# Hymba layer step: prompt attention, gated mixing, paged decode, output projection

A Trainium2 kernel in Tile, and a series of changes to it. Each change is traced through the code, then its result is given.

The first phase normalises 16 prompt tiles, transposes them into split hi and lo copies in `hT`, and runs eight weight units over them with three matmuls per product, storing queries, keys, values and gates in DRAM tiles. The second phase walks eight heads: `maxima` finds row shifts ahead of time, `values` does the softmax and value products, and the remaining projections fill the gaps on the tensor engine. The sample's decode over cached pages and the output projection are woven in by generators. The tensor engine runs in the order in which the code issues its work, where `later` and `pump` place deferred steps by an estimated clock. Tiles share slots by tag (`s8` 16, `s4` 11, `t2` 10), and the framework adds the waits for every data dependency and every slot.

## The inputs

The reference program's inputs, by name, type and shape:

~~~text
x_prompt: float32 [1, 2048, 1024]
x_sample: float32 [8, 1, 1024]
cache_k: float32 [1, 40, 128, 8, 64]
cache_v: float32 [1, 40, 128, 8, 64]
cache_logf: float32 [1, 40, 128, 8]
page_table: int32 [8, 4]
g_norm: float32 [1, 1024]
w_in: float32 [1, 1024, 3592]
b_f: float32 [1, 8]
g_q: float32 [1, 64]
g_k: float32 [1, 64]
g_v: float32 [1, 512]
w_s: float32 [1, 4, 128, 128]
b_s: float32 [1, 4, 128]
w_out: float32 [1, 1024, 1024]
~~~

## The kernel

This version passes the check below. Parts that the changes do not touch are left out, as marked.

~~~python
from contextlib import ExitStack
from itertools import chain
import concourse.bass as bass
import concourse.tile as tile
from concourse import bass_utils, mybir
from concourse.masks import make_identity
from concourse._compat import with_exitstack
F32 = mybir.dt.float32
F32R = mybir.dt.float32r
BF16 = mybir.dt.bfloat16
I32 = mybir.dt.int32
AF = mybir.ActivationFunctionType
ALU = mybir.AluOpType
AX = mybir.AxisListType
PSUM = bass.MemoryType.PSUM
DRAM = bass.MemoryType.DRAM
P = 128
SEQ = 2048
D = 1024
KT = D // P
NT = SEQ // P
NH = 8
HD = 64
NG = 4
EPS = 1e-6
SCALE = HD ** -0.5
BIG = 1e30
DB = 8
NPG = 4
D_IN = 3592
OQ, OK, OV, OF = 0, 512, 1024, 1536
OZA, OU, OGV, OZC = 1544, 2056, 2568, 3080
NCP = 2
FILL = 0.41
FILL7 = 0.42
LAG = 6400.0
AVB = 8
WK = 10
FGAP = 1500.0
NSC = 2
NTP = 3
NAV = 2
QCS = (0, 1, 2, 3)
DSUM = 4
AHEAD = 0.6
QLEAD = 3
PRE = 1.2
DEC = (3300, 15000, 26000, 14000)
DSTART = 2
OAHEAD = 2
KORDER = (4, 5, 6, 7, 0, 1, 2, 3)
WOENG = ('act',)
OFIRST = 1
PAIRS = (14,)
KSTART = 8
PACE = 800.0
SSTART = 10000.0
NBET = 2
GLAG = 2500.0
RLAG = 2800.0
LAG2 = [0.0] * 14 + [1500.0, 6000.0]
TLAG = 1300.0
TLAG0 = 1300.0
ACLAG = 5000.0
@with_exitstack
def hymba_step(ctx, tc, x_prompt, x_sample, cache_k, cache_v, cache_logf, page_table, g_norm, w_in,
               b_f, g_q, g_k, g_v, w_s, b_s, w_out,
               y_prompt, y_sample, k_prompt, v_prompt, logf_prompt,
               k_sample, v_sample, logf_sample, gv_sample):
    nc = tc.nc
    n_phys = cache_k.shape[1]
    x = x_prompt[0]
    xs = x_sample.rearrange("b s d -> (b s) d")
    w = w_in[0]
    wo = w_out[0]
    y = y_prompt[0]
    ys = y_sample.rearrange("b s d -> (b s) d")
    k_out = k_prompt[0, 0].rearrange("s h d -> s (h d)")
    v_out = v_prompt[0, 0].rearrange("s h d -> s (h d)")
    lf_out = logf_prompt[0, 0]
    ks_out = k_sample[0].rearrange("b s h d -> (b s) (h d)")
    vs_out = v_sample[0].rearrange("b s h d -> (b s) (h d)")
    lfs_out = logf_sample[0].rearrange("b s h -> (b s) h")
    gvs_out = gv_sample[0].rearrange("b s g c -> (b s) (g c)")
    ck = cache_k[0].rearrange("n p h d -> n p (h d)")
    cv = cache_v[0].rearrange("n p h d -> n p (h d)")
    clf = cache_logf[0]
    const = ctx.enter_context(tc.tile_pool(name="const", bufs=1))
    big = ctx.enter_context(tc.tile_pool(name="big", bufs=16))
    med = ctx.enter_context(tc.tile_pool(name="med", bufs=11))
    wk = ctx.enter_context(tc.tile_pool(name="wk", bufs=WK))
    sm = ctx.enter_context(tc.tile_pool(name="sm", bufs=12))
    dr = ctx.enter_context(tc.tile_pool(name="dr", bufs=1, space=DRAM))
    cnt = [0]
    def tname(t):
        cnt[0] += 1
        return f"{t}_{cnt[0]}"
    def s8(dt=F32, t="s8"):
        return big.tile([P, 2048], dt, tag="s8", name=tname(t))
    def s4(dt=F32, t="s4"):
        return med.tile([P, D], dt, tag="s4", name=tname(t))
    def raw2():
        return med.tile([P, 512], F32, tag="raw", bufs=3, name=tname("raw"))
    def s2(dt=F32, t="s2"):
        return wk.tile([P, 512], dt, tag="t2", name=tname(t))
    def small(n):
        return sm.tile([P, 8], F32, tag="sm", name=tname("sm"))[:, :n]
    pool_of = {}
    def bank(tag, n=512):
        pool, bufs = pool_of[tag]
        return pool.tile([P, n], F32, tag=tag, bufs=bufs, name=tname(tag))
    class Pe:
        clock = 0.0
        waiting = []
        given = 0
        decode, side, steps = 1e12, 1e12, None
    def pe(ns):
        Pe.clock += ns
    def later(ns, fn):
        Pe.given += 1
        Pe.waiting.append((Pe.clock + ns, Pe.given, fn))
        Pe.waiting.sort(key=lambda w_: w_[:2])
    def pump(all_=False):
        while Pe.waiting and (all_ or Pe.waiting[0][0] <= Pe.clock):
            Pe.waiting.pop(0)[2]()
        if not all_ and Pe.clock >= Pe.side:
            m = next(mgen)
            mdone[0] += m
            Pe.side = Pe.clock + PACE if mdone[0] < AHEAD * MT else 1e12
        if not all_ and Pe.clock >= Pe.decode:
            Pe.decode = Pe.clock + (next(Pe.steps, None) or 1e12)
    def mm(out, lhsT, rhs, start, stop, ns):
        nc.tensor.matmul(out, lhsT, rhs, start=start, stop=stop)
        pe(ns)
    def transpose(out, in_, idn):
        nc.tensor.transpose(out, in_, idn)
        pe(109)
    ctx.enter_context(tc.manual_schedule(engines={mybir.EngineType.PE}))
    zero1 = const.tile([P, 1], F32, name="zero1")
    nc.vector.memset(zero1, 0.0)
    nc.scalar.activation(sm.tile([P, 8], F32, tag="sm", name="junk0")[:, :1], zero1, AF.Square, bias=zero1)
    ident = const.tile([P, P], F32, name="ident")
    make_identity(nc, ident)
    identb = const.tile([P, P], BF16, name="identb")
    nc.vector.tensor_copy(identb, ident)
    maskf = s2(t="maskf")[:, :P]
    nc.gpsimd.memset(maskf, 0.0)
    nc.gpsimd.affine_select(maskf, maskf, pattern=[[-1, P]], compare_op=ALU.is_ge, fill=BIG,
                            base=0, channel_multiplier=1)
    maskb = const.tile([P, 2, P], BF16, name="maskb")
# ... lines 151 to 156 left out
    mhalf = const.tile([P, 8], F32, name="mhalf")
    nc.gpsimd.memset(mhalf, -0.5)
    pt_sb = const.tile([1, DB * NPG], I32, name="pt_sb")
    gT = const.tile([P, KT], F32, name="gT")
    nc.scalar.dma_start(gT, g_norm[0].rearrange("(k p) -> p k", p=P), allow_slow_non_contiguous=True)
    gqk = const.tile([P, 2, HD], F32, name="gqk")
    bfb = const.tile([P, NH], F32, name="bfb")
    gvT = const.tile([P, NG], F32, name="gvT")
    bsb = const.tile([P, NG, P], F32, name="bsb")
    w00 = const.tile([DB, NG], F32, name="w00")
    fz_all = const.tile([P, NT, NH], F32, name="fz_all")
    last = const.tile([NH, 4], F32, name="last")
    wst = s4(F32R, "wst").rearrange("s (g t) -> s g t", g=NG)
    hTs = const.tile([P, KT, 40], F32R, name="hTs")
    qk_hi = dr.tile([2 * 512, SEQ], F32, name="qk_hi")
    qk_lo = dr.tile([2 * 512, SEQ], F32, name="qk_lo")
    v_st = dr.tile([NH, P, NT, HD], F32, name="v_st")
    mixT = dr.tile([512, SEQ], F32, name="mixT")
    mT = dr.tile([512, SEQ], F32, name="mT")
    zT = dr.tile([512, SEQ], F32, name="zT")
    aT = dr.tile([512, SEQ], F32, name="aT")
    kx = dr.tile([NH, 4, SEQ], F32, name="kx")
    rT = dr.tile([NH, SEQ], F32, name="rT")
    p_s = dr.tile([DB, D_IN], F32, name="p_s")
    q_s = dr.tile([DB, 512], F32, name="q_s")
    kept = dr.tile([P, 512], F32, name="kept")
    mrow = dr.tile([NH, 2, SEQ], F32, name="mrow")
    tiny = dr.tile([3, DB, NH], F32, name="tiny")
    def rstd_of(ss, n, rows, inv_n):
        r = small(n)[:rows]
        nc.gpsimd.tensor_scalar(r, ss, inv_n, EPS, op0=ALU.mult, op1=ALU.add)
        nc.gpsimd.tensor_tensor(r, r, mhalf[:rows, :n], op=ALU.pow)
        return r
    def split(hi, lo, src, eng):
        if eng == "act":
            nc.scalar.copy(hi, src)
        elif eng == "dve":
            nc.vector.tensor_copy(hi, src)
        else:
            nc.gpsimd.tensor_scalar(hi, src, 1.0, 0.0, op0=ALU.mult, op1=ALU.add)
        nc.vector.tensor_tensor(lo, src, hi.bitcast(F32), op=ALU.subtract)
    def split_weights(hi, lo, src, g, eng):
        if eng == "act":
            nc.scalar.activation(hi, src, AF.Copy, scale=g)
        else:
            nc.gpsimd.tensor_scalar(hi, src, g, 0.0, op0=ALU.mult, op1=ALU.add)
        nc.vector.scalar_tensor_tensor(lo, src, g, hi.bitcast(F32), op0=ALU.mult, op1=ALU.subtract)
# ... lines 204 to 224 left out
    def load_unit(segs, raws=None, between=None):
        n = sum(m for _, m in segs)
        out = []
        for k in range(KT):
            if k % 2 == 0:
                hi, lo = (s4(F32R, t)[:, :2 * n].rearrange("p (k f) -> p k f", k=2) for t in ("wh", "wl"))
            raw = (raws[k] if raws else raw2())[:, :n]
            c0 = 0
            for (o, m) in segs:
# ... lines 234 to 241 left out
    def norm_tile(xa, xv, rows=P):
        nc.sync.dma_start(xv, xa)
        junk = wk.tile([P, D], BF16, tag="t2", name=tname("junk"))[:rows]
        ss = small(1)[:rows]
        nc.scalar.activation(junk, xv, AF.Square, bias=zero1[:rows], accum_out=ss)
        r = rstd_of(ss, 1, rows, 1.0 / D)
        nc.vector.tensor_scalar(xv, xv, r, None, op0=ALU.mult)
        return xv
    xpair = {}
    def norm_prompt(i):
        if i < NT - 4:
            if i % 2 == 0:
                xpair[i // 2] = s8(t="xp")
            xv = xpair[i // 2][:, (i % 2) * D:(i % 2 + 1) * D]
        else:
            xv = s4(t="xt")
        return norm_tile(x[i * P:(i + 1) * P], xv)
# ... lines 259 to 272 left out
    def turn_sample(hv):
        pt = bank("tp")
        for k in range(KT):
            transpose(pt[:, k * DB:(k + 1) * DB], hv[:, k * P:(k + 1) * P], ident[:DB, :DB])
        p3 = pt[:, :KT * DB].rearrange("p (k t) -> p k t", k=KT)
        nc.vector.memset(hTs.bitcast(F32), 0.0)
        split(hTs[:, :, 0:DB], hTs[:, :, 32:32 + DB], p3, "act")
    def together(*gens):
        gens = list(gens)
        while gens:
            for g in list(gens):
                if next(g, None) is None:
                    gens.remove(g)
                else:
                    pump()
    def tok_products(unit, n, i):
        t = slice((i % 4) * P, (i % 4 + 1) * P)
        po = bank("acc")
        for k in range(KT):
            wh, wl = unit[k]
            hi, lo = (a[:, k % 4, t] for a in hT[i // 4][k // 4])
            mm(po[:, :n], hi, wh, k == 0, False, n * 0.422)
            mm(po[:, :n], hi, wl, False, False, n * 0.422)
            mm(po[:, :n], lo, wh, False, k == KT - 1, n * 0.422)
            yield 1
        return po
    def sample_products(unit, n, segs):
# ... lines 300 to 305 left out
        t = s2()
        nc.scalar.copy(t[:DB, :n], po[32:32 + DB, :n])
        nc.vector.tensor_tensor(t[:DB, :n], t[:DB, :n], po[:DB, :n], op=ALU.add)
        c0 = 0
# ... lines 310 to 312 left out
    def norm_factors(src, n, width, rows=P):
        sq = s2(t="sq")[:rows, :n * width]
        nc.scalar.activation(sq, src, AF.Square, bias=zero1[:rows])
        ss = small(n)[:rows]
        nc.vector.tensor_reduce(ss, sq.rearrange("p (n d) -> p n d", n=n), axis=AX.X, op=ALU.add)
        return rstd_of(ss, n, rows, 1.0 / width)
    def scaled(src, r, n, width, rows=P):
        o = s2(t="nrm")[:rows]
        ov = o[:, :n * width].rearrange("p (n d) -> p n d", n=n)
        nc.vector.tensor_tensor(ov, src.rearrange("p (n d) -> p n d", n=n),
                                r.unsqueeze(2).to_broadcast([rows, n, width]), op=ALU.mult)
        return o, ov
    def mul_g(ov, a, b, gap, width, rows=P):
        nc.vector.tensor_tensor(ov[:, a:b], ov[:, a:b], gap.unsqueeze(1).to_broadcast([rows, b - a, width]),
                                op=ALU.mult)
    def qkv_tile(u, unit, i):
        po = yield from tok_products(unit, 392 if u == 3 else 384, i)
        t0 = i * P
        hs = list(range(6 * u, 6 * u + 6))
        nq = len([h for h in hs if h < 8])
        nk = len([h for h in hs if 8 <= h < 16])
        nv = len([h for h in hs if h >= 16])
        m = nq + nk
        if m:
# ... lines 337 to 339 left out
            def scale():
# ... lines 341 to 343 left out
                if nk:
                    mul_g(ov, nq, m, gqk[:, 1], HD)
                    h0 = hs[nq] - 8
                    nc.sync.dma_start(k_out[t0:t0 + P, h0 * HD:(h0 + nk) * HD], o[:, nq * HD:m * HD])
                def turn():
                    pt = bank("tp")
                    for j in range(m // 2):
                        transpose(pt[:, j * P:(j + 1) * P], o[:, j * P:(j + 1) * P], ident)
                    hi, lo = s2(F32R, "qkh")[:, :cols], s2(F32R, "qkl")[:, :cols]
                    split(hi, lo, pt[:, :cols], "act")
                    for src, dst in ((hi, qk_hi), (lo, qk_lo)):
                        nc.sync.dma_start(dst[f0:f0 + cols, t0:t0 + P].rearrange("(j p) t -> p j t", p=P),
                                          src.rearrange("p (j t) -> p j t", t=P).bitcast(F32))
                later(LAG + LAG2[i] - RLAG, turn)
            later(RLAG, scale)
        if nv:
            c0 = m * HD
            h0 = hs[m] - 16
            vo = s2(t="vo")
            nc.scalar.copy(vo[:, :nv * HD], po[:, c0:c0 + nv * HD])
            nc.sync.dma_start(v_out[t0:t0 + P, h0 * HD:(h0 + nv) * HD], vo[:, :nv * HD])
            nc.sync.dma_start(v_st[h0:h0 + nv, :, i].rearrange("h p d -> p h d"),
                              vo[:, :nv * HD].rearrange("p (h d) -> p h d", d=HD))
        if u == 3:
            nc.vector.tensor_tensor(fz_all[:, i], po[:, 384:392], bfb, op=ALU.add)
    def gv_tile(unit, i):
        po = yield from tok_products(unit, 512, i)
        r = norm_factors(po, NG, P)
        hi, lo = s2(F32R, "gvh"), s2(F32R, "gvl")
        def scale():
            o, _ = scaled(po, r, NG, P)
            split(hi, lo, o, "act")
        def mix():
            mx = s2(t="mx")
            mx3 = mx.rearrange("c (g t) -> c g t", g=NG)
            for b in range(2):
                pm = bank("pm").rearrange("c (g t) -> c g t", g=2)
                for g2 in range(2):
                    g = 2 * b + g2
                    mm(pm[:, g2], hi[:, g * P:(g + 1) * P], wst[:, g], True, False, 109)
                    mm(pm[:, g2], lo[:, g * P:(g + 1) * P], wst[:, g], False, True, 109)
                for g2 in range(2):
                    g = 2 * b + g2
                    nc.vector.scalar_tensor_tensor(mx3[:, g], pm[:, g2, :P], gvT[:, g:g + 1], bsb[:, g],
                                                   op0=ALU.mult, op1=ALU.add)
                    nc.vector.scalar_tensor_tensor(mx3[:, g], pm[:, g2, P:], gvT[:, g:g + 1], mx3[:, g],
                                                   op0=ALU.mult, op1=ALU.add)
            nc.sync.dma_start(mixT[:, i * P:(i + 1) * P].rearrange("(g c) t -> c g t", c=P), mx3)
        later(RLAG, scale)
        later(LAG + LAG2[i], mix)
    def feat_steps(po, unit, f0, cp):
        for k in range(KT):
            wh, wl = unit[k]
            a, b = wh[:, f0:f0 + P], wl[:, f0:f0 + P]
            hi, lo = (t[:, k % 4] for t in hT[cp][k // 4])
            mm(po, a, hi, k == 0, False, 216)
            mm(po, a, lo, False, False, 216)
            mm(po, b, hi, False, k == KT - 1, 216)
            yield 648
    def twice_silu(po):
        th, sz = s2(t="th"), s2(t="sz")
        nc.scalar.activation(th, po, AF.Tanh, bias=zero1, scale=0.5)
        nc.vector.scalar_tensor_tensor(sz, th, 1.0, po, op0=ALU.add, op1=ALU.mult)
        return sz
    def cols_of(t, f, cp):
        return t[f * P:(f + 1) * P, cp * 512:(cp + 1) * 512]
    def u_steps(unit, f0, f, cp, tag, mx):
        nc.sync.dma_start(mx, cols_of(mixT, f, cp))
        po = bank(tag)
        yield from feat_steps(po, unit, f0, cp)
        nc.vector.scalar_tensor_tensor(mx, mx, 0.5, po, op0=ALU.mult, op1=ALU.mult)
    def zc_steps(unit, f0, f, cp, tag, mx):
        po = bank(tag)
        yield from feat_steps(po, unit, f0, cp)
        sz = twice_silu(po)
        nc.gpsimd.tensor_tensor(mx, mx, sz, op=ALU.mult)
        nc.sync.dma_start(cols_of(mT, f, cp), mx)
    def za_steps(unit, f0, f, cp, tag):
        po = bank(tag)
        yield from feat_steps(po, unit, f0, cp)
        nc.sync.dma_start(cols_of(zT, f, cp), twice_silu(po))
    def gates():
        ones8 = s2(t="ones8")[:NH]
        nc.vector.memset(ones8, 1.0)
        for r in range(2, 4):
            for b in range(4):
                nc.sync.dma_start(kx[:, r, b * 512:(b + 1) * 512], ones8)
        lf = s2(t="lf")[:, :NT * NH]
        lf3 = lf.rearrange("p (n h) -> p n h", h=NH)
        steps = log_sigmoid(lf, fz_all.rearrange("p n h -> p (n h)"), P, NT * NH, lambda n: s2(t="lsig")[:, :n])
        def step():
            if next(steps, 1) is None:
                later(GLAG, step)
            else:
                nc.sync.dma_start(lf_out.rearrange("(n p) h -> p n h", p=P), lf3, allow_slow_non_contiguous=True)
                later(3000, turn)
        def turn():
            for b in range(4):
                pt = bank("tp")
                for j in range(4):
                    transpose(pt[:NH, j * P:(j + 1) * P], lf3[:, 4 * b + j], ident)
                lT, cs = s2(t="lT")[:NH], s2(t="cs")[:NH]
                nc.scalar.copy(lT, pt[:NH])
                nc.vector.tensor_tensor_scan(cs, ones8, lT, 0.0 if b == 0 else last[:, b - 1:b],
                                             op0=ALU.mult, op1=ALU.add)
                nc.vector.tensor_copy(last[:, b:b + 1], cs[:, 511:512])
                ch, cl = s2(F32R, "ch")[:NH], s2(F32R, "cl")[:NH]
                split(ch, cl, cs, "act")
                for r, t in enumerate((ch, cl)):
                    nc.sync.dma_start(kx[:, r, b * 512:(b + 1) * 512], t.bitcast(F32))
        later(GLAG, step)
    B = DB
    BH = DB * NH
    am_s = dr.tile([B, D], F32, name="am_s")
    z_s = dr.tile([B, 512], F32, name="z_s")
    o_s = dr.tile([B, NPG, NH * 576], F32, name="o_s")
    def silu2(z):
        th = s2(t="th")[:B]
        nc.scalar.activation(th, z, AF.Tanh, bias=zero1[:B], scale=0.5)
        nc.vector.scalar_tensor_tensor(th, th, 1.0, z, op0=ALU.add, op1=ALU.mult)
        return th
    def from_ps(o, n=512):
        t = s2(t="ps")[:B, :n]
        nc.sync.dma_start(t, p_s[:, o:o + n])
        return t
    def decode_gate():
        gvp = from_ps(OGV)
# ... lines 471 to 515 left out
    def page_loads(b, gs, jobs):
        prev = dmas.pop(0)
        for g in gs:
            at = pt_sb[0:1, b * NPG + g:b * NPG + g + 1]
            with (tc.issue_after(prev.ins) if prev is not None else ExitStack()):
                reg = nc.sync.value_load(at, min_val=0, max_val=n_phys - 1)
            for src, dst in jobs:
                ins = nc.sync.dma_start(dst(g), src[bass.ds(reg, 1)].rearrange("o p f -> (o p) f"))
        dmas.append(ins)
    def gates_and_scores(t):
        return (t[:, i * NPG * BH:(i + 1) * NPG * BH].rearrange("p (n m) -> p n m", n=NPG) for i in range(2))
# ... lines 527 to 540 left out
    def decode_attention():
# ... lines 542 to 578 left out
        for b in range(B):
            hs = slice(b * NH, (b + 1) * NH)
            vb = s8(t="vb").rearrange("p (g f) -> p g f", g=NPG)
            page_loads(b, range(NPG), [(cv, lambda g: vb[:, g])])
            def summed(b=b, vb=vb):
                po = bank("tp")
                for g in range(NPG):
                    mm(po[g * 32:(g + 1) * 32], prT[:, g, b * NH:b * NH + 32], vb[:, g], True, True, 216)
                t = s2(t="ob")
                nc.scalar.copy(t, po)
                for g in range(NPG):
                    nc.sync.dma_start(o_s[b, g, :NH * 512].rearrange("(n f) -> n f", n=NH), t[g * 32:g * 32 + NH])
            later(DEC[3], summed)
            yield DEC[2]
    def decode_out():
        am = s4(t="am")[:B]
        a2 = am[:, :512]
        nc.sync.dma_start(am[:, 512:], am_s[:, 512:])
        prs = small(NH)[:B]
        nc.sync.dma_start(prs, tiny[2])
        nc.vector.tensor_tensor(a2.rearrange("p (n d) -> p n d", n=NH),
                                from_ps(OV).rearrange("p (n d) -> p n d", n=NH),
                                prs.unsqueeze(2).to_broadcast([B, NH, HD]), op=ALU.mult)
        o4, ob, zb = s8(t="o4")[:B], s2(t="ob")[:B], s2(t="zb")[:B]
        nc.sync.dma_start(o4.rearrange("b (g n d) -> b g n d", g=NPG, n=NH),
                          o_s.rearrange("b g (n x) -> b g n x", n=NH)[:, :, :, :HD])
        nc.vector.tensor_reduce(ob, o4.rearrange("b (g f) -> b f g", g=NPG), axis=AX.X, op=ALU.add)
        nc.sync.dma_start(zb, z_s)
        nc.vector.tensor_tensor(a2, a2, ob, op=ALU.add)
        nc.vector.scalar_tensor_tensor(a2, a2, 0.5, zb, op0=ALU.mult, op1=ALU.mult)
        return am
    def out_sample(am):
        pt = bank("tp")
        for k in range(KT):
            transpose(pt[:, k * B:(k + 1) * B], am[:, k * P:(k + 1) * P], ident[:B, :B])
        p3 = pt[:, :KT * B].rearrange("p (k t) -> p k t", k=KT)
        amT = s2(F32R, "amTs")[:, :KT * 40].rearrange("p (k t) -> p k t", k=KT)
        nc.vector.memset(amT.bitcast(F32), 0.0)
        split(amT[:, :, 0:B], amT[:, :, 32:32 + B], p3, "act")
        xys = s4(t="xys")[:B]
        nc.sync.dma_start(xys, xs)
        yield
        for f in range(2):
            po = bank("sc")
            for k in range(KT):
                wh, wl = wo_hl[k, f]
                mm(po[:40], amT[:, k], wh, k == 0, False, 216)
                mm(po[:40], amT[:, k], wl, False, k == KT - 1, 216)
            t = s2(t="so")[:B]
            nc.scalar.copy(t, po[32:32 + B])
            nc.vector.tensor_tensor(t, t, po[:B], op=ALU.add)
            xf = xys[:, f * 512:(f + 1) * 512]
            nc.vector.tensor_tensor(xf, t, xf, op=ALU.add)
        nc.sync.dma_start(ys, xys)
    def fill_weights(o):
        hi, lo = (s4(F32R, t).rearrange("p (k f) -> p k f", k=KT) for t in ("fh", "fl"))
        for half in range(2):
            raw = raw2().rearrange("p (k f) -> p k f", k=4)
            nc.sync.dma_start(raw, w[half * 512:(half + 1) * 512, o:o + P].rearrange("(k p) f -> p k f", p=P))
            for k in range(4):
                kk = 4 * half + k
                nc.gpsimd.tensor_scalar(raw[:, k], raw[:, k], gT[:, kk:kk + 1], 0.0, op0=ALU.mult, op1=ALU.add)
            sl = slice(4 * half, 4 * half + 4)
            nc.gpsimd.tensor_scalar(hi[:, sl], raw, 1.0, 0.0, op0=ALU.mult, op1=ALU.add)
            nc.gpsimd.tensor_tensor(lo[:, sl], raw, hi[:, sl].bitcast(F32), op=ALU.subtract)
        return [(hi[:, k], lo[:, k]) for k in range(KT)]
    def filler():
        jobs = [(o + f * P, f) for f in range(4) for o in (OZA, OU, OZC)] if NCP < 4 else []
        nxt = fill_weights(jobs[0][0]) if jobs else None
        mxs = {}
        units = []
        for n, (o, f) in enumerate(jobs):
# ... lines 651 to 653 left out
            if n + 2 >= len(jobs):
                continue
            unit = units.pop()
            for cp in range(NCP, 4):
                if n % 3 == 0:
                    yield from za_steps(unit, 0, f, cp, "fl")
                elif n % 3 == 1:
                    mxs[cp] = s2(t="mxu")
                    yield from u_steps(unit, 0, f, cp, "fl", mxs[cp])
                else:
                    yield from zc_steps(unit, 0, f, cp, "fl", mxs.pop(cp))
                yield 0
        for cp in range(NCP, 4):
# ... lines 667 to 672 left out
            yield 0
            while "k1" not in heads.get(NH - 1, {}):
                yield -1
            load_out_weights(0)
    def fillers():
        yield from filler()
        load_out_weights(1)
        yield from out_tiles()
    fgen = fillers()
    debt, hold = [0.0], [0.0]
    def fill(ns):
        debt[0] += ns
        while debt[0] > 0 and Pe.clock >= hold[0]:
            got = next(fgen, None)
            if got is None or got < 0:
                debt[0] = 0.0
                return
            if got == 0:
                hold[0] = Pe.clock + FGAP
            debt[0] -= got
    def load_keys(h):
        k2 = s8(F32R, "k2")
        b = 512 + h * HD
        nc.sync.dma_start(k2[:HD].bitcast(F32), qk_hi[b:b + HD])
        nc.sync.dma_start(k2[HD:HD + 4].bitcast(F32), kx[h])
        return dict(h=h, k2=k2)
    def load_values(hd):
        k1 = s8(F32R, "k1")
        h = hd["h"]
        b = 512 + h * HD
        nc.sync.dma_start(k1[:HD].bitcast(F32), qk_hi[b:b + HD])
        nc.sync.dma_start(k1[HD:].bitcast(F32), qk_lo[b:b + HD])
        vst = s4(t="vst").rearrange("p (n e) -> p n e", e=HD)
        nc.sync.dma_start(vst, v_st[h])
        hd.update(k1=k1, vst=vst)
    def pieces(nk):
        n = (nk + 511) // 512
        if nk % n == 0 and (nk // n) % 2 == 0 and nk // n >= 256:
            return [(a * (nk // n), nk // n) for a in range(n)]
        return [(a * 512, min(512, nk - a * 512)) for a in range(n)]
    def load_queries(h, c):
        while (h, c) not in shifted:
            if next(mgen, None) is None:
                pump(all_=True)
        t = s4(F32R, "q2")
        a, cs = h * HD, slice(c * 512, (c + 1) * 512)
        nc.sync.dma_start(t[:HD, :512].bitcast(F32), qk_hi[a:a + HD, cs])
        nc.sync.dma_start(t[HD:, :512].bitcast(F32), qk_hi[a:a + HD, cs])
        nc.sync.dma_start(t[:HD, 512:].bitcast(F32), qk_lo[a:a + HD, cs])
        nc.sync.dma_start(t[HD:HD + 2, 512:].bitcast(F32), kx[h, 2:4, cs])
        nc.sync.dma_start(t[HD + 2:HD + 4, 512:].bitcast(F32), mrow[h, :, cs])
        return t
    def load_hi(h, c):
        t = s4(F32R, "q1")
        a, cs = h * HD, slice(c * 1024, (c + 1) * 1024)
        nc.sync.dma_start(t[:HD].bitcast(F32), qk_hi[a:a + HD, cs])
        nc.sync.dma_start(t[HD:HD + 2].bitcast(F32), kx[h, 2:4, cs])
        return t
    def maxima(hd):
        h = hd["h"]
        nxt = load_hi(h, 0)
        for c in range(2):
# ... lines 735 to 737 left out
            for i in range(8 * c, 8 * c + 8):
                cut = pieces((i + 1) * P)
                if i % 4 == 0:
                    part = sm.tile([P, 4, len(cut)], F32, tag="mn", bufs=3, name=tname("mn"))
                for n, (c0, m) in enumerate(cut):
                    sp = bank("tp")[:, :m]
                    end = n == len(cut) - 1
                    mm(sp, q[:HD + 2, (i % 8) * P:(i % 8 + 1) * P], hd["k2"][:HD + 2, c0:c0 + m], True, not end,
                       max(m, 256) * 0.422)
                    if end:
# ... lines 748 to 753 left out
    def shifts(h, c, part):
        mx = sm.tile([P, 2, 4], F32R, tag="mx", bufs=2, name=tname("mx"))
        if c:
            m4 = small(4)
            nc.vector.tensor_reduce(m4, part, axis=AX.X, op=ALU.min)
        else:
            m4 = part[:, :, 0]
        nc.vector.tensor_scalar(mx[:, 0], m4, -1.0, None, op0=ALU.mult)
        nc.vector.scalar_tensor_tensor(mx[:, 1], m4, -1.0, mx[:, 0].bitcast(F32), op0=ALU.mult, op1=ALU.subtract)
        def turn():
            shifted.add((h, c))
            pt = bank("tp")
            transpose(pt[:8, :P], mx.rearrange("p r n -> p (r n)").bitcast(F32), ident)
            t = s2(t="mt")[:8, :P]
            nc.scalar.copy(t, pt[:8, :P])
            for r in range(2):
                nc.sync.dma_start(mrow[h, r, c * 512:(c + 1) * 512].rearrange("(n p) -> n p", p=P), t[4 * r:4 * r + 4])
        later(1500, turn)
    avq = []
    def run_av(keep):
        while len(avq) > keep:
            avq.pop(0)()
# ... lines 776 to 778 left out
    def flush(slot, fn=None):
        if slot in due and fn in (None, due[slot]):
            due.pop(slot)()
    def values(hd):
        h = hd["h"]
        for at, c in enumerate(QCS):
# ... lines 785 to 834 left out
                            def done():
                                pt = bank("tp")
                                transpose(pt[:4, :P], rs, ident)
                                t = s2(t="rt")[:4, :P]
                                nc.scalar.copy(t, pt[:4, :P])
                                nc.sync.dma_start(rT[h, c * 512:(c + 1) * 512].rearrange("(n p) -> n p", p=P), t)
                                if h == NH - 1:
                                    finished[0] += 1
                                    for i in range(OFIRST if finished[0] == 1 else 0):
                                        prepare(i)
# ... lines 845 to 851 left out
    MT = 17408 * 0.422
    VT = 17408 * 0.422 * 4
    heads = {}
    def all_maxima():
        for h in range(NH):
            yield from maxima(heads[h])
            if h + 1 < NH:
                load_values(heads[h + 1])
    wo_hl = {}
    def load_out_weights(f):
        for n, k in enumerate(KORDER):
            if n % 2 == 0:
                t = s8(F32R, "wo")
            hi, lo = (t[:, (2 * (n % 2) + r) * 512:(2 * (n % 2) + r + 1) * 512] for r in range(2))
            raw = raw2()
            nc.sync.dma_start(raw, wo[k * P:(k + 1) * P, f * 512:(f + 1) * 512])
            split(hi, lo, raw, WOENG[n % len(WOENG)])
            wo_hl[k, f] = hi, lo
    def rows_of(t, t0):
        return t[:, t0:t0 + P].rearrange("(k p) t -> p k t", p=P)
    def out_inputs(i):
        t0 = i * P
        az = s4(t="az")
        a4, z4 = (az[:, b * 512:(b + 1) * 512].rearrange("p (k t) -> p k t", k=4) for b in range(2))
        m4, r4 = (s2(t=t).rearrange("p (k t) -> p k t", k=4) for t in ("m4", "r4"))
        nc.sync.dma_start(a4, rows_of(aT, t0))
        nc.sync.dma_start(z4, rows_of(zT, t0))
        nc.sync.dma_start(m4, rows_of(mT, t0))
        rv = rT[:, t0:t0 + P].rearrange("(k o) t -> o k t", o=2)
        for o in range(2):
            nc.sync.dma_start(r4[o * HD:(o + 1) * HD], rv[o].partition_broadcast(HD))
        nc.gpsimd.tensor_tensor(z4, z4, r4, op=ALU.mult)
        nc.vector.scalar_tensor_tensor(a4, a4, 0.5, z4, op0=ALU.mult, op1=ALU.mult)
        am = s8(F32R, "am")
        hi, lo = (am[:, r * D:(r + 1) * D].rearrange("p (k t) -> p k t", k=KT) for r in range(2))
        split(hi[:, 4:], lo[:, 4:], m4, "act")
        split(hi[:, :4], lo[:, :4], a4, "act")
        return hi, lo
    def out_products(i, hi, lo, tags):
        xy = s4(t="xy")
        nc.sync.dma_start(xy, x[i * P:(i + 1) * P])
        for f in range(2):
            fs = slice(f * 512, (f + 1) * 512)
            po = bank(tags[f])
            for n, k in enumerate(KORDER):
                wh, wl = wo_hl[k, f]
                mm(po, hi[:, k], wh, n == 0, False, 216)
                mm(po, hi[:, k], wl, False, False, 216)
                mm(po, lo[:, k], wh, False, n == KT - 1, 216)
                yield 648
            nc.vector.tensor_tensor(xy[:, fs], xy[:, fs], po, op=ALU.add)
            if i == NT - 1:
                nc.scalar.dma_start(y[i * P:(i + 1) * P, fs], xy[:, fs])
        if i < NT - 1:
            nc.scalar.dma_start(y[i * P:(i + 1) * P], xy)
    finished = [0]
    ins = {}
    def prepare(i):
        if i < NT and i not in ins and finished[0] > i // 4:
            ins[i] = out_inputs(i)
    last_phase = [False]
    def out_tiles():
        am = gs = None
        for i in range(NT):
            prepare(i)
            while i not in ins :
                yield -1
                prepare(i)
            for n in range(1, OAHEAD + 1):
                prepare(i + n)
            if i == 9:
                for _ in Pe.steps:
                    pass
                pump(all_=True)
                am = decode_out()
            if i == 10:
                gs = out_sample(am)
                next(gs)
            yield from out_products(i, *ins.pop(i), ("sc", "av") if last_phase[0] else ("fl", "fl"))
            if i == 10:
                next(gs, None)
    mgen = all_maxima()
    mdone = [0.0]
    SEGS = [[(0, 384)], [(384, 384)], [(768, 384)], [(1152, 392)],
            [(OGV, 512)], [(OU, 256), (OZC, 256)], [(OU + 256, 256), (OZC + 256, 256)], [(OZA, 512)]]
    WID = [sum(m for _, m in s) for s in SEGS]
    order = [3, 0, 1, 2, 4, 5, 6, 7]
    with ExitStack() as p1:
        psa = p1.enter_context(tc.tile_pool(name="psa", bufs=2, space=PSUM, reuse_waits="tile"))
        pool_of.update(acc=(psa, 4), tp=(psa, 2), pm=(psa, 2))
        normd = {0: norm_prompt(0)}
        raws = [s8(t="wraw") for _ in range(2)]
        units = {order[0]: load_unit(SEGS[order[0]], [raws[k // 4][:, (k % 4) * 512:(k % 4 + 1) * 512]
                                                      for k in range(KT)],
                                     lambda: turn_tile(0, normd.pop(0)))}
        normd[1] = norm_prompt(1)
        nc.sync.dma_start(pt_sb, page_table.rearrange("b n -> (b n)").unsqueeze(0))
# ... lines 949 to 961 left out
        def mix_weights():
            wsp = bank("tp")
            for g in range(NG):
                transpose(wsp[:, g * P:(g + 1) * P], wsr[:, g * P:(g + 1) * P], ident)
            wsp3 = wsp.rearrange("s (g t) -> s g t", g=NG)
            split(wst[:, :, :P], wst[:, :, P:], wsp3, "act")
        for pos, u in enumerate(order):
            unit = units.pop(u)
            nxt = order[pos + 1] if pos + 1 < len(order) else None
            group = []
            if u <= 4:
                for i in range(NT):
                    if pos == 0:
                        if i + 2 < NT:
                            normd[i + 2] = norm_prompt(i + 2)
                        if i + 1 == NT - 1:
                            pump(all_=True)
                            turn_tile(i + 1, normd.pop(i + 1))
                        elif i + 1 < NT - 1:
                            later(TLAG if i else TLAG0, lambda i=i: turn_tile(i + 1, normd.pop(i + 1)))
                        if i == 2:
                            mix_weights()
                            sample = norm_tile(xs, s4(t="xt")[:DB], DB)
                            later(20000, lambda: turn_sample(sample))
                    group.append(qkv_tile(u, unit, i) if u <= 3 else gv_tile(unit, i))
                    if i == NT - 2:
                        group.insert(0, sample_products(unit, WID[u], SEGS[u]))
                    if u == 4 and i == KSTART:
                        Pe.decode, Pe.steps = Pe.clock, chain(decode_qk(), decode_scores())
                    if i not in (PAIRS if pos else (NT - 2,)):
                        together(*group)
                        group = []
                    if i == (NT - 2 if pos == 0 else 7):
                        units[nxt] = load_unit(SEGS[nxt])
                if u == 3:
                    gates()
            else:
                for cp in range(NCP):
                    for f in range(2):
                        if u < 7:
                            mx = s2(t="mxu")
                            of = 2 * (u - 5) + f
                            group = [u_steps(unit, f * P, of, cp, "acc", mx),
                                     zc_steps(unit, 256 + f * P, of, cp, "acc", mx)]
                        else:
                            group = [za_steps(unit, g * P, g, cp, "acc") for g in (2 * f, 2 * f + 1)]
                        if cp == NCP - 1 and f == 1:
                            group.insert(0, sample_products(unit, WID[u], SEGS[u]))
                        together(*group)
                    if u == 7 and cp == 0:
                        heads[0] = load_keys(0)
                        load_values(heads[0])
                        Pe.side = Pe.clock + SSTART
                    if cp == 0 and nxt is not None:
                        units[nxt] = load_unit(SEGS[nxt])
        for _ in Pe.steps:
            pass
        pump(all_=True)
    psb = ctx.enter_context(tc.tile_pool(name="psb", bufs=1, space=PSUM, reuse_waits="tile"))
    pool_of.update(sc=(psb, NSC), tp=(psb, NTP), av=(psb, NAV), fl=(psb, 1))
    ring = []
    for t in [s8(t="p"), s8(t="p"), s4(t="p")]:
        ring += [t[:, a:a + 512] for a in range(0, t.shape[1], 512)]
    accs = [s2(t="acc") for _ in range(2)]
    Pe.side = 1e12
    while mdone[0] < AHEAD * MT:
        c = next(mgen)
        mdone[0] += c
        fill(c * PRE)
        pump()
    qload[0, QCS[0]] = load_queries(0, QCS[0])
    for h in range(NH):
        if h + 1 < NH:
            heads[h + 1] = load_keys(h + 1)
        vdone = 0.0
        if h == DSTART - 1:
            decode_gate()
        if h == DSTART:
            Pe.decode, Pe.steps = Pe.clock, decode_attention()
        for c in values(heads[h]):
            vdone += c
            fill(c * (FILL if h < NH - 1 else FILL7))
            pump()
            while mdone[0] / MT < min(h + vdone / VT + AHEAD, NH):
                m = next(mgen, None)
                if m is None:
                    mdone[0] = NH * MT
                    break
                mdone[0] += m
                fill(m * (FILL if h < NH - 1 else FILL7))
                pump()
    run_av(0)
# ... lines 1054 to 1058 left out
_INS = ['x_prompt', 'x_sample', 'cache_k', 'cache_v', 'cache_logf', 'page_table', 'g_norm', 'w_in',
        'b_f', 'g_q', 'g_k', 'g_v', 'w_s', 'b_s', 'w_out']
_OUTS = [((1, 2048, 1024), 'float32'), ((8, 1, 1024), 'float32'), ((1, 1, 2048, 8, 64), 'float32'),
         ((1, 1, 2048, 8, 64), 'float32'), ((1, 1, 2048, 8), 'float32'), ((1, 8, 1, 8, 64), 'float32'),
         ((1, 8, 1, 8, 64), 'float32'), ((1, 8, 1, 8), 'float32'), ((1, 8, 1, 4, 128), 'float32')]
def kernel(**inputs):
# ... lines 1065 to 1071 left out
    for name in _INS:
        a = _np.ascontiguousarray(inputs[name])
        arrays[f"in_{name}_dram"] = a
        args.append(nc.dram_tensor(f"in_{name}_dram", a.shape, _mybir.dt.from_np(a.dtype), kind="ExternalInput").ap())
    for i, (shape, dtype) in enumerate(_OUTS):
        dt = _mybir.dt.from_np(_np.dtype(dtype))
        args.append(nc.dram_tensor(f"out_{i}_dram", shape, dt, kind="ExternalOutput").ap())
    with _tile.TileContext(nc, schedule_with_timeline_sim=True) as tc:
        hymba_step(tc, *args)
    r = _run(nc, [arrays], core_ids=[0])
    return tuple(r.results[0][f"out_{i}_dram"] for i in range(len(_OUTS)))
~~~

## The check

Each version is built for the chip and then run in the instruction-level simulator with its race detector on. The run must end, and the outputs must be finite and agree with the reference within bounds. A version can fail by a data race (a PSUM bank conflict among them), a semaphore race, a deadlock, NaN or inf, wrong values, a read of memory that it has not written, or a refusal by the build. The simulator fills memory that was never written with NaN and refuses most reads of bytes that still belong to an earlier tile. Tile gives a tile its slot at its first write; tiles of one tag take their slots in the order in which the code first writes them, while other ready work may be reordered; a deadlock over slots is found when the kernel is built.

## Change 1, to the kernel above

~~~diff
--- before.py
+++ after.py
@@ -129,6 +129,9 @@
             Pe.side = Pe.clock + PACE if mdone[0] < AHEAD * MT else 1e12
         if not all_ and Pe.clock >= Pe.decode:
             Pe.decode = Pe.clock + (next(Pe.steps, None) or 1e12)
+    def until(ready):
+        while not ready():
+            Pe.waiting.pop(0)[2]()
     def mm(out, lhsT, rhs, start, stop, ns):
         nc.tensor.matmul(out, lhsT, rhs, start=start, stop=stop)
         pe(ns)
@@ -437,20 +440,23 @@
             else:
                 nc.sync.dma_start(lf_out.rearrange("(n p) h -> p n h", p=P), lf3, allow_slow_non_contiguous=True)
                 later(3000, turn)
-        def turn():
-            for b in range(4):
-                pt = bank("tp")
-                for j in range(4):
-                    transpose(pt[:NH, j * P:(j + 1) * P], lf3[:, 4 * b + j], ident)
-                lT, cs = s2(t="lT")[:NH], s2(t="cs")[:NH]
-                nc.scalar.copy(lT, pt[:NH])
-                nc.vector.tensor_tensor_scan(cs, ones8, lT, 0.0 if b == 0 else last[:, b - 1:b],
-                                             op0=ALU.mult, op1=ALU.add)
-                nc.vector.tensor_copy(last[:, b:b + 1], cs[:, 511:512])
+        def turn(b=0):
+            pt = bank("tp")
+            for j in range(4):
+                transpose(pt[:NH, j * P:(j + 1) * P], lf3[:, 4 * b + j], ident)
+            lT, cs = s2(t="lT")[:NH], s2(t="cs")[:NH]
+            nc.scalar.copy(lT, pt[:NH])
+            nc.vector.tensor_tensor_scan(cs, ones8, lT, 0.0 if b == 0 else last[:, b - 1:b],
+                                         op0=ALU.mult, op1=ALU.add)
+            nc.vector.tensor_copy(last[:, b:b + 1], cs[:, 511:512])
+            def parts():
                 ch, cl = s2(F32R, "ch")[:NH], s2(F32R, "cl")[:NH]
                 split(ch, cl, cs, "act")
                 for r, t in enumerate((ch, cl)):
                     nc.sync.dma_start(kx[:, r, b * 512:(b + 1) * 512], t.bitcast(F32))
+                if b < 3:
+                    turn(b + 1)
+            later(GLAG, parts)
         later(GLAG, step)
     B = DB
     BH = DB * NH
~~~

The change splits `turn` in `gates` into one deferred step per block, moves the `ch`/`cl` split into a later `parts`, and adds an uncalled helper `until`. Two things are to be checked: whether all four blocks of `kx` rows 0 and 1 are written before `load_keys(0)` reads them, and whether the `t2` slots held by `ones8`, `lf` and `cs` across the steps leave enough for the tiles written between.

`order` begins with unit 3, so `gates()` precedes units 0, 1, 2, 4, 5, 6 and the first half of 7, after which `load_keys(0)` stands. Each of units 0 to 2 advances `Pe.clock` by at least 16 × 24 × 384 × 0.422 = 62,226 ns, and the whole stretch by about 373,000 ns. `step` is unchanged. The four `later(GLAG, parts)` add 10,000 ns, and, with each deferral rounded up to the next `pump`, more than 120 calls of `step` would be needed to use up the rest. `parts` calls `turn(b + 1)` until `b` is 3, each call with its own `b` and `cs`, after `last[:, b - 1:b]` was written. All eight stores into rows 0 and 1 of `kx` are traced before the load, which then waits for them.

`t2` has `WK = 10` slots. Between a `turn` and its `parts`, `ones8`, `lf` and `cs` hold three. In units 0 to 2 an `o` lives 3,600 ns against 3,889 ns per tile; the extra 6,000 ns at tile 15 lets three overlap. `qkh` and `qkl`, or `ch` and `cl`, make eight. Two slots stay free for short-lived tiles such as `sq`, so no tile waits on `parts`. `until` has no caller.

Verdict: it passes the check.

Result: the version passed the check.

## Change 2, to the kernel above

~~~diff
--- before.py
+++ after.py
@@ -35,6 +35,7 @@
 FILL7 = 0.42
 LAG = 6400.0
 AVB = 8
+NPAIR = 3
 WK = 10
 FGAP = 1500.0
 NSC = 2
@@ -46,7 +47,7 @@
 QLEAD = 3
 PRE = 1.2
 DEC = (3300, 15000, 26000, 14000)
-DSTART = 2
+DSTART = 7
 OAHEAD = 2
 KORDER = (4, 5, 6, 7, 0, 1, 2, 3)
 WOENG = ('act',)
@@ -54,6 +55,7 @@
 PAIRS = (14,)
 KSTART = 8
 PACE = 800.0
+NBIG = {"s8": 16}
 SSTART = 10000.0
 NBET = 2
 GLAG = 2500.0
@@ -86,7 +88,7 @@
     cv = cache_v[0].rearrange("n p h d -> n p (h d)")
     clf = cache_logf[0]
     const = ctx.enter_context(tc.tile_pool(name="const", bufs=1))
-    big = ctx.enter_context(tc.tile_pool(name="big", bufs=16))
+    big = ctx.enter_context(tc.tile_pool(name="big", bufs=1))
     med = ctx.enter_context(tc.tile_pool(name="med", bufs=11))
     wk = ctx.enter_context(tc.tile_pool(name="wk", bufs=WK))
     sm = ctx.enter_context(tc.tile_pool(name="sm", bufs=12))
@@ -95,8 +97,8 @@
     def tname(t):
         cnt[0] += 1
         return f"{t}_{cnt[0]}"
-    def s8(dt=F32, t="s8"):
-        return big.tile([P, 2048], dt, tag="s8", name=tname(t))
+    def s8(dt=F32, t="s8", tag="s8"):
+        return big.tile([P, 2048], dt, tag=tag, bufs=NBIG[tag], name=tname(t))
     def s4(dt=F32, t="s4"):
         return med.tile([P, D], dt, tag="s4", name=tname(t))
     def raw2():
@@ -170,7 +172,7 @@
     hTs = const.tile([P, KT, 40], F32R, name="hTs")
     qk_hi = dr.tile([2 * 512, SEQ], F32, name="qk_hi")
     qk_lo = dr.tile([2 * 512, SEQ], F32, name="qk_lo")
-    v_st = dr.tile([NH, P, NT, HD], F32, name="v_st")
+    v_st = dr.tile([SEQ, 512], F32, name="v_st")
     mixT = dr.tile([512, SEQ], F32, name="mixT")
     mT = dr.tile([512, SEQ], F32, name="mT")
     zT = dr.tile([512, SEQ], F32, name="zT")
@@ -362,8 +364,7 @@
             vo = s2(t="vo")
             nc.scalar.copy(vo[:, :nv * HD], po[:, c0:c0 + nv * HD])
             nc.sync.dma_start(v_out[t0:t0 + P, h0 * HD:(h0 + nv) * HD], vo[:, :nv * HD])
-            nc.sync.dma_start(v_st[h0:h0 + nv, :, i].rearrange("h p d -> p h d"),
-                              vo[:, :nv * HD].rearrange("p (h d) -> p h d", d=HD))
+            nc.sync.dma_start(v_st[t0:t0 + P, h0 * HD:(h0 + nv) * HD], vo[:, :nv * HD])
         if u == 3:
             nc.vector.tensor_tensor(fz_all[:, i], po[:, 384:392], bfb, op=ALU.add)
     def gv_tile(unit, i):
@@ -702,9 +703,13 @@
         b = 512 + h * HD
         nc.sync.dma_start(k1[:HD].bitcast(F32), qk_hi[b:b + HD])
         nc.sync.dma_start(k1[HD:].bitcast(F32), qk_lo[b:b + HD])
-        vst = s4(t="vst").rearrange("p (n e) -> p n e", e=HD)
-        nc.sync.dma_start(vst, v_st[h])
-        hd.update(k1=k1, vst=vst)
+        if h % 2 == 0:
+            vst = s8(t="vst").rearrange("p (n e) -> p n e", e=P)
+            nc.sync.dma_start(vst, v_st[:, h * HD:(h + 2) * HD].rearrange("(n p) e -> p n e", p=P))
+            hd["vp"] = vst
+        else:
+            hd["vp"] = heads[h - 1]["vp"]
+        hd.update(k1=k1, vst=hd["vp"][:, :, (h % 2) * HD:(h % 2 + 1) * HD])
     def pieces(nk):
         n = (nk + 511) // 512
         if nk % n == 0 and (nk // n) % 2 == 0 and nk // n >= 256:
@@ -919,16 +924,16 @@
                 prepare(i)
             for n in range(1, OAHEAD + 1):
                 prepare(i + n)
-            if i == 9:
+            if i == 13:
                 for _ in Pe.steps:
                     pass
                 pump(all_=True)
                 am = decode_out()
-            if i == 10:
+            if i == 14:
                 gs = out_sample(am)
                 next(gs)
             yield from out_products(i, *ins.pop(i), ("sc", "av") if last_phase[0] else ("fl", "fl"))
-            if i == 10:
+            if i == 14:
                 next(gs, None)
     mgen = all_maxima()
     mdone = [0.0]
@@ -1020,7 +1025,7 @@
     psb = ctx.enter_context(tc.tile_pool(name="psb", bufs=1, space=PSUM, reuse_waits="tile"))
     pool_of.update(sc=(psb, NSC), tp=(psb, NTP), av=(psb, NAV), fl=(psb, 1))
     ring = []
-    for t in [s8(t="p"), s8(t="p"), s4(t="p")]:
+    for t in [s8(t="p")] + [s4(t="p") for _ in range(NPAIR)]:
         ring += [t[:, a:a + 512] for a in range(0, t.shape[1], 512)]
     accs = [s2(t="acc") for _ in range(2)]
     Pe.side = 1e12
~~~

The change loads values per head pair from a row-major `v_st` into one `s8` tile, rebuilds `ring` from one `s8` and three `s4` tiles, and delays the sample's decode steps. Two things are to be checked: whether the `s8` and `s4` tiles live together always fit their 16 and 11 slots, and whether `vst` gives each head, odd ones included, its own values in the layout the products expect.

At head 7, where `DSTART` now starts decoding, `s8` holds eight `hT` tiles (chunks 2 and 3, two halves, hi and lo), one `p`, and one each of `k1`, `k2` and `vst`: 12 of 16. The kernel above at head 2 holds eight, two `p`, two `k1` and two `k2`, leaving two slots for the same `decode_attention`; here four are left, one of them for the `am` that `done` prepares. Earlier heads peak at 8 + 2 + 2 + 2 + 1 = 15, and in unit 7 the 12 `hT` tiles left after `cp` 0 and head 0's `k2`, `k1` and `vst` also make 15. `fill` hands out at most 124,300 ns, which the filler's 24 chains of 5,184 ns consume, so output tiles follow `run_av(0)` with eight `wo` and three `am`. In `s4`, one `p` and two `vst` become three `p`: the peak stays.

`v_st` now has token rows and 64 columns per head; unit 2 stores heads 0 and 1, unit 3 heads 2 to 7. `"(n p) e -> p n e"` puts token 128n + p at `[p, n]`, 16 × 128 = 2048 elements, head h in columns 0 to 63 and h + 1 in 64 to 127. The slice by `h % 2` has the old index order. Odd heads read `heads[h - 1]["vp"]`, set one call earlier.

Verdict: it passes the check.

Result: the version passed the check.

## Change 3, on top of change 2

~~~diff
--- before.py
+++ after.py
@@ -55,7 +55,7 @@
 PAIRS = (14,)
 KSTART = 8
 PACE = 800.0
-NBIG = {"s8": 16}
+NBIG = {"s8": 14, "vb": 2}
 SSTART = 10000.0
 NBET = 2
 GLAG = 2500.0
~~~

The change sets the `s8` entry of `NBIG` from 16 to 14 and adds an entry `vb` of 2. Two things are to be checked: whether the `s8` tiles that must be live at once, the `hT` tiles among them, fit in 14 slots, and whether the `vb` tiles of `decode_attention` are requested under the tag that the new entry names.

`tok_products` reads `hT[i // 4][k // 4]` as a hi and a lo tile, sliced `a[:, k % 4, t]`: four chunks, two halves, two tiles, which is 16 tiles of 4 × 512 columns, the size of tag `s8`. They are filled while unit 3 runs. Every chunk is read again by units 0, 1, 2 and 4, so none is released during unit 3. With 14 slots, chunks 0 to 2 take 12 and the first pair of chunk 3 takes two. The hi tile of `hT[3][1]` finds none.

The tensor engine keeps program order. Tile 12's products at `k` = 4 read that hi tile, so the engine stops there, and every matmul that would give back a chunk stands behind. The tile waits for a slot, the slot for a later matmul, that matmul for the tile. Unit 3's eight `wh` and `wl` tiles stay held too, with `wst` and untransposed `xt` tiles filling all 11 `s4` slots, so the next unit's weights and its three `raw` slots stall as well.

`vb = s8(t="vb")` passes only a name; its tag is the default `"s8"`. The entry `vb` moves nothing out of the 14 slots.

Verdict: it deadlocks.

Result: the version deadlocked.

~~~text
DeadlockException: Deadlock detected!
Tile raw_162_1019 (needed by I-1020, InstDMACopy from kernel.py::236) is waiting for a slot of tag 'raw' of pool 'med' (bufs=3); all of that tag's slots are held by raw_157_1005, raw_158_1009, raw_161_1015.
Tile hh_132_847 (needed by I-861, InstTensorCopy from kernel.py::194) is waiting for a slot of tag 's8' of pool 'big' (bufs=14); all of that tag's slots are held by hh_130_845, hh_14_154, hh_16_156, hh_60_404, hh_62_406, hh_95_630, hh_97_632, hl_131_846, hl_15_155, hl_17_157, hl_61_405, hl_63_407, hl_96_631, hl_98_633.
[cut]
~~~

## Change 4, on top of change 2

~~~diff
--- before.py
+++ after.py
@@ -924,7 +924,7 @@
                 prepare(i)
             for n in range(1, OAHEAD + 1):
                 prepare(i + n)
-            if i == 13:
+            if i == 9:
                 for _ in Pe.steps:
                     pass
                 pump(all_=True)
~~~

The change moves the draining of `Pe.steps` and the call of `decode_out` from output tile 13 to tile 9, leaving `out_sample` at tile 14. Two things are to be checked: whether the `s4` slot that `am` holds from tile 9 to tile 14 leaves enough for `az`, `xy` and `xys`, and whether the remaining steps of `decode_attention` can all be issued by tile 9, with `o_s` complete before `decode_out` reads it.

`decode_out` gives `am` an `s4` slot at tile 9, and the transposes in `out_sample` at tile 14 read it last. Between them `out_inputs` uses one `az` per prepared tile, freed by the `split` of `a4`, and `out_products` one `xy`, freed by its store. With `OAHEAD` = 2 that is three `az`, two overlapping `xy`, `am` and, at tile 14, `xys`: seven of 11. Adding the ring's three `p` gives ten. No `az` or `xy` needs `out_sample` to be freed.

`for _ in Pe.steps` takes every remaining trip of `decode_attention` whatever the clock says; each trip traces its page loads and queues `summed`, and `pump(all_=True)` traces all that is queued. `fill` hands out at most 124,300 ns during the heads and the filler's 24 chains of 5,184 ns consume it, so tile 9 comes after `run_av(0)`. Eight `wo` and three `am` tiles then leave five `s8` slots. A `vb` without a slot waits for an earlier one, which its own four matmuls free; they need `prT`, that `vb` and a `tp` bank emptied by `nc.scalar.copy(t, po)`. All 32 stores into `o_s` are traced before the load of `o4`, which waits for them.

Verdict: it passes the check.

Result: the version passed the check.

## Change 5, on top of change 2

~~~diff
--- before.py
+++ after.py
@@ -55,7 +55,7 @@
 PAIRS = (14,)
 KSTART = 8
 PACE = 800.0
-NBIG = {"s8": 16}
+NBIG = {"s8": 15, "vb": 2}
 SSTART = 10000.0
 NBET = 2
 GLAG = 2500.0
~~~

The change gives the tag `s8` 15 slots in `NBIG` where it had 16, and lists a tag `vb` with 2. Two things are to be checked: whether any call of `s8` passes `vb` as its tag, so that tiles leave the shared slots, and whether 15 slots hold every `s8` tile whose lifetime overlaps, including all the hi and lo tiles of `hT`.

In `decode_attention` the call is `vb = s8(t="vb")`. The signature is `s8(dt=F32, t="s8", tag="s8")`, and `t` only feeds `tname`. The page tiles therefore keep the tag `s8`, and the entry `vb` reserves nothing for them. All the sharing stays within 15 slots.

`hT[i // 4][k // 4]` yields a hi and a lo tile for each of four chunks and two halves, so 16 `s8` tiles. Unit 3 runs first and fills them; units 0, 1, 2 and 4 read every chunk again, so none returns its slot meanwhile. Chunks 0 to 2 hold 12 and the first pair of chunk 3 makes 14. `split` writes hi before lo, so the hi tile of `hT[3][1]` takes slot 15 and its lo tile waits.

Tile 12 at `k` = 4 needs that lo tile in `mm(po[:, :n], lo, wh, ...)`. The tensor engine keeps program order and halts there, ahead of every unit whose matmuls would release a chunk: lo tile, slot, later matmul, lo tile. Unit 3's eight weight tiles, `wst` and waiting `xt` tiles also fill the 11 `s4` slots, so the next unit's `wh` and three `raw` tiles stop behind them.

Verdict: it deadlocks.

Result: the version deadlocked.

~~~text
DeadlockException: Deadlock detected!
Tile raw_162_1019 (needed by I-1020, InstDMACopy from kernel.py::236) is waiting for a slot of tag 'raw' of pool 'med' (bufs=3); all of that tag's slots are held by raw_157_1005, raw_158_1009, raw_161_1015.
Tile hl_133_848 (needed by I-862, InstTensorTensor from kernel.py::199) is waiting for a slot of tag 's8' of pool 'big' (bufs=15); all of that tag's slots are held by hh_130_845, hh_132_847, hh_14_154, hh_16_156, hh_60_404, hh_62_406, hh_95_630, hh_97_632, hl_131_846, hl_15_155, hl_17_157, hl_61_405, hl_63_407, hl_96_631, hl_98_633.
[cut]
~~~
